# A change to a kernel

A Trainium2 kernel in raw Bass. Each change is traced through the code before it is run; then its result is given, and at the end why.

## The inputs

From the reference program:

~~~python
D_MODEL = 1024
BATCH = 1
SEQ = 2048
DEPTH = 1
DEC_BATCH = 8
DEC_SEQ = 16
PAST_LEN = 128
CHUNK = 64
D_MIX = D_MODEL
D_A = D_MIX // 2
D_B = D_MIX - D_A
N_GROUPS_A = 4
GROUP_DIM_A = D_A // N_GROUPS_A
GMLP_CHUNK = 128
N_HEADS_B = 8
HEAD_DIM_B = D_B // N_HEADS_B
LEFT_CHUNKS = 8
BAND = (LEFT_CHUNKS + 1) * CHUNK
MAX_REL = 128
N_REL = 2 * MAX_REL + 1
D_IN = 3 * D_A + 4 * D_B
ALPHA = (2 * DEPTH) ** 0.25
BETA = (8 * DEPTH) ** -0.25
LN_EPS = 1e-5
kernel_name = "hybrid_gmlp_bandattn_stream_step"
_drawn_inputs = setup_inputs
def setup_inputs(seed: int = 0) -> dict:
    key = jax.random.key(seed)
    ks = jax.random.split(key, 13)
    kv_past = min(LEFT_CHUNKS * CHUNK, PAST_LEN)
    def nrm(k, shape):
        return jax.random.normal(k, shape, jnp.float32)
    return {
        'x_prompt': nrm(ks[0], (BATCH, SEQ, D_MODEL)),
        'x_sample': nrm(ks[1], (DEC_BATCH, DEC_SEQ, D_MODEL)),
        'cache_k': nrm(ks[2], (DEPTH, DEC_BATCH, kv_past, N_HEADS_B, HEAD_DIM_B)),
        'cache_v': nrm(ks[3], (DEPTH, DEC_BATCH, kv_past, N_HEADS_B, HEAD_DIM_B)),
        'w_in': nrm(ks[4], (DEPTH, D_MODEL, D_IN)) * (D_MODEL ** -0.5),
        'w_sgu': nrm(ks[5], (DEPTH, N_GROUPS_A, GMLP_CHUNK, GMLP_CHUNK)) * (GMLP_CHUNK ** -0.5),
        'b_sgu': 1.0 + 0.1 * nrm(ks[6], (DEPTH, N_GROUPS_A, GMLP_CHUNK)),
        'ln_v_g': 1.0 + 0.1 * nrm(ks[7], (DEPTH, D_A)),
        'ln_v_b': 0.02 * nrm(ks[8], (DEPTH, D_A)),
        'rel_bias': 0.2 * nrm(ks[9], (DEPTH, N_HEADS_B, N_REL)),
        'w_out': nrm(ks[10], (DEPTH, D_MIX, D_MODEL)) * (D_MIX ** -0.5 * BETA),
        'ln_g': 1.0 + 0.1 * nrm(ks[11], (DEPTH, D_MODEL)),
        'ln_b': 0.02 * nrm(ks[12], (DEPTH, D_MODEL)),
    }
def setup_inputs(seed=0):
    import zlib
    import numpy as np
    out = dict(_drawn_inputs(seed))
    spreads = {}
    factors = {'b_sgu': 4.051, 'ln_v_b': 2.957, 'rel_bias': 8.0, 'ln_b': 2.906}
    for name, (base, spread) in spreads.items():
        noise = np.random.default_rng([zlib.crc32(name.encode()), seed]).standard_normal(out[name].shape)
        drawn = base * np.exp(spread * noise) if base else spread * noise
        out[name] = __import__('jax').numpy.asarray(drawn.astype(out[name].dtype))
    for name, factor in factors.items():
        out[name] = (out[name] * factor).astype(out[name].dtype)
    return out
~~~

## The kernel

This version passes the check below. Parts that the changes do not touch are left out, as marked.

~~~python
import numpy as np
import concourse.bass as bass
from concourse import mybir
from contextlib import ExitStack
P = 128
D = 1024
KC = D // P
HK = KC // 2
SEQ = 2048
SB, SN = 8, 16
T = SEQ + SB * SN
TILES = T // P
PTILES = SEQ // P
GRP = 4
HD = 64
HEADS = 8
PAST = 128
SKEYS = PAST + SN
WIN = 640
CLIP = 128
REL = 6 * P
KEEP = 512
NEAR = 320
ALPHA = 2.0 ** 0.25
EPS = 1e-5
QSCALE = -(HD ** -0.5)
MASKED = 3.0e38
KR = 6
TAIL = 4
IDLE_PRODUCTS = 11
HALF_S = SB * SN // 2
# ... lines 32 to 34 left out
WIDTH = [512, 576]
# ... lines 36 to 39 left out
NP = len(PAIRS)
OPS = 7
ALL_PAIRS = PASSES * NP
SUM_OF = [0, 2, 0, 1, 0, 3, 2]
FINAL = [(0, 0), (1, 1), (1, 0), (0, 1)]
# ... lines 45 to 59 left out
def unit_of(n):
    pas, kind, g0 = pair_of(n // 4)
    dg, tb = FINAL[n % 4]
    return pas, kind, g0 + dg, tb
NUNITS = 4 * ALL_PAIRS
def counted(kinds):
    out = {}
    for n in range(NUNITS):
        if unit_of(n)[1] in kinds:
            out[n] = len(out) + 1
    return out
U_COUNT = counted(("u",))
ZA_COUNT = counted(("za",))
HANDED = counted(("z", "za", "q", "k"))
U_UNITS = list(U_COUNT)
def stores():
    place, count, turn = {}, [0] * 4, 0
    def staged(event, slots, each):
        place[event] = [(s, count[s]) for s in slots]
        for s in slots:
            count[s] += each
    for event in EVENTS:
        if event[0] == "va":
            staged(event, [2 + event[1] % 2], 2 if event[1] == TILES - 1 else 1)
        elif event[0] == "v":
            if event[1] in (0, V_MID):
                place["before", event[1]] = list(count)
            staged(event, [event[1] % 4 if event[1] >= V_MID else 2 + event[1] % 2], 1)
            turn = 0
        elif event[2] >= 3:
# ... lines 90 to 107 stand in the diff
    m, p = divmod(step, OPS)
    pas = m // NP
    first, last = pas * NP * OPS, (pas + 1) * NP * OPS
    out = []
    if step - first in FIRST_IN:
        out += [("op", pas * NP, FIRST_IN[step - first])]
    b, p_b = divmod(step - LAG, OPS)
    if step - LAG >= first and b + 1 < (pas + 1) * NP:
        out.append(("op", b + 1, p_b))
    return out + [("piece", pas + 1, j) for j in PIECES_IN.get(last - step, ())]
# ... lines 118 to 124 left out
    for pas in range(PASSES):
# ... lines 126 to 176 left out
UNITS = [(t, p) for t in range(PTILES) for p in range(GRP)]
# ... lines 178 to 198 left out
def key_runs(t):
# ... lines 200 to 203 left out
    first = (t - 4) % KR
    n = 2 if KR - first in (1, 2) else 3
    return [(first, n, 512 - n * P), ((first + n) % KR, 5 - n, 512)]
def score_columns(t):
    return (key_runs(t)[0][2], 512 if t == 2 else key_tiles(t) * P)
def skewed(s_skew, heads, queries, past, keys):
    first = WIN - 1 - past
    flat = s_skew.rearrange("h i m -> h (i m)")[heads, first:first + queries * REL]
    return flat.rearrange("h (i m) -> i h m", m=REL)[:, :, 0:keys]
def hybrid_stream_step(nc, x, x_t, x_tiles, w_tok, w_pair, w_o, w_sgu, b_sgu, ln_v_g, ln_v_b, ln_v_cols, rel_rev, ln_g, ln_b,
                       cache_k, cache_v, y_out, v_all, k_tail, gv_out):
# ... lines 215 to 218 left out
    with ctx:
        def dram(name, shape, dt=f32):
            return nc.dram_tensor(name, shape, dt).ap()
# ... lines 222 to 229 stand in the diff
        s_skew = dram("s_skew", [HEADS, P, REL + 1])
        base = -(-nc.sbuf_base // 64) * 64
        def at(name, offset, shape, dt=f32):
            return nc.alloc_sbuf_tensor_at(name, [P, *shape], dt, offset=base + offset)
        x_slot = 8 * HK * WIDTH[1]
        xo_h = [[at(f"xo_h{a}_{p}", x_slot * X_SLOT[a][p], [HK, n], f32r) for p in range(OPS)] for a, n in enumerate(WIDTH)]
        xo_l = [[at(f"xo_l{a}_{p}", x_slot * X_SLOT[a][p] + 4 * HK * n, [HK, n], f32r) for p in range(OPS)]
                for a, n in enumerate(WIDTH)]
        xo_f = [[at(f"xo_f{a}_{p}", x_slot * X_SLOT[a][p] + 4 * HK * n, [HK, n]) for p in range(OPS)]
                for a, n in enumerate(WIDTH)]
        lnvg, lnvb, bs, wt, wts = (at(name, x_slot * j + 8 * HK * WIDTH[0], shape) for j, (name, shape) in enumerate((
            ("lnvg", [512]), ("lnvb", [512]), ("bs", [GRP, P]), ("wt", [GRP, P]), ("wts", [GRP, P]))))
        copy_at = 8 * HK * WIDTH[1] * OPS
        copies = [at(f"copy{j}", copy_at + 4 * WIDTH[1] * i, [WIDTH[1]]) for j, i in enumerate((1, 0, 2))]
# ... lines 244 to 256 left out
        st = [at(f"st{s}", st_at + 4 * WIDTH[1] * s, [WIDTH[1]]) for s in range(4)]
        mixb_at = st_at + 16 * WIDTH[1]
        mixb = [at(f"mixb{s}", mixb_at + 4 * WIDTH[1] * s, [WIDTH[1]]) for s in range(2)]
        rel = at("rel", mixb_at, [512])
        cs_at = mixb_at + 8 * WIDTH[1]
        cs = [at(f"cs{s}", cs_at + 4 * WIDTH[1] * s, [WIDTH[1]]) for s in range(2)]
# ... lines 263 to 265 left out
        xt_h = [at(f"xt_h{b}", a, [HK, P], f32r) for b, a in enumerate(xt_at)]
        xt_l = [at(f"xt_l{b}", a + 2048, [HK, P], f32r) for b, a in enumerate(xt_at)]
        xt_f = [at(f"xt_f{b}", a + 2048, [HK, P]) for b, a in enumerate(xt_at)]
        here = cs_at + 8 * WIDTH[1]
# ... lines 270 to 274 left out
        stats_v, mv_v, rstd_v = at("stats_v", here + 96, [6]), at("mv_v", here + 128, [2]), at("rstd_v", here + 160, [1])
        shift_v, spare = at("shift_v", here + 256, [1]), at("spare", here + 192, [1])
        v_cols = at("v_cols", here + 224, [2 * GRP])
# ... lines 278 to 285 stand in the diff
        low, den, rden = (at(name, x_at[1] + 32256 + 64 * j, [SLOTS + 1]) for j, name in enumerate(("low", "den", "rden")))
        stats_o = at("stats_o", x_at[1] + 32448, [12])
        mv = [at(f"mv_o{s}", x_at[1] + 32512 + 64 * s, [2]) for s in range(2)]
        rstd = [at(f"rstd_o{s}", x_at[1] + 32640 + 64 * s, [1]) for s in range(2)]
        shift = [at(f"shift{s}", x_at[1] + 32672 + 64 * s, [1]) for s in range(2)]
        v = [at(f"v{s}", a, [512])
             for s, a in enumerate((mixb_at, mixb_at + 2048, cs_at, cs_at + 2048, x_at[2] + 20480, u_at + 5632))]
        wo_h = [at("wo_h0", x_at[2], [KC, 512], f32r), at("wo_h1", x_at[4], [KC, 512], f32r)]
        z = [at(f"z{s}", x_at[2] + 16384 + 2048 * s, [GRP, P]) for s in range(2)]
        wo_l = [at("wo_l0", x_at[3], [KC, 512], f32r), at("wo_l1", ring_at, [KC, 512], f32r)]
        wo_raw = [at("wo_raw0", x_at[3], [KC, 512]), at("wo_raw1", ring_at, [KC, 512])]
        yh = [at(f"yh{s}", x_at[3 + s] + 16384, [KC, P], f32r) for s in range(2)]
        yl = [at(f"yl{s}", x_at[3 + s] + 20480, [KC, P], f32r) for s in range(2)]
        yr = [at(f"yr{s}", x_at[3 + s] + 20480, [KC, P]) for s in range(2)]
        r = [at(f"r{s}", ring_at + 16384 + 4096 * s, [D]) for s in range(2)]
        gain, offset = at("gain", ring_at + 24576, [D]), at("offset", ring_at + 28672, [D])
# ... lines 302 to 311 left out
        s_ps = [ctx.enter_context(nc.psum_tensor(f"s_ps{h}", [P, 1024], f32)) for h in range(2)]
        pt_both = ctx.enter_context(nc.psum_tensor("pt_ps", [P, 2, 8, HD], f32))
# ... lines 314 to 341 left out
        xt_loaded = [[sem(f"xt_loaded{b}_{h}") for h in range(2)] for b in range(3)]
# ... lines 343 to 363 left out
        handed = sem("handed")
        u_gelu = sem("u_gelu")
        finished = sem("finished")
        za_scaled = sem("za_scaled")
        st_stored = [sem(f"st_stored{s}") for s in range(4)]
# ... lines 369 to 373 left out
        vn_ready = sem("vn_ready")
        mix_done = sem("mix_done")
        mix_copied = sem("mix_copied")
# ... lines 377 to 383 stand in the diff
        y_loaded = [sem(f"y_loaded{s}") for s in range(2)]
        r_loaded = [sem(f"r_loaded{s}") for s in range(2)]
        bias_loaded = sem("bias_loaded")
# ... lines 387 to 392 left out
        scored = sem("scored")
# ... lines 394 to 427 left out
        s_turned = sem("s_turned")
        s_copied = sem("s_copied")
        s_weighed = sem("s_weighed")
# ... lines 431 to 437 stand in the diff
            return held[:, m % 2, 0:WIDTH[0]] if SPLIT[pas] == 1 else held[:, :, 0:WIDTH[pas] // 2]
        def wide(held, pas):
            held = held[:, 0:WIDTH[pas]]
            return held if SPLIT[pas] == 1 else held.rearrange("p (c j) -> p c j", c=2)
        def unit_sum(n):
            pas, kind, _, tb = unit_of(n)
            return u[FINAL[n % 4][0]][tb] if kind == "u" or pas and kind == "k" else cs[n % 2]
        def key_slots(rows, i, first, count):
# ... lines 446 to 452 stand in the diff
            return s_ps[0][:, 0:512] if V_CYCLES + half > NU // 2 and half % 2 else out_ps[:]
        def out_free(half):
            return half - 1 if V_CYCLES + half > NU // 2 else half
# ... lines 456 to 461 left out
        def _(sp):
# ... lines 463 to 471 left out
            def load_xo(kc):
                for p, at_k, tb in ((0, kc, 0), (4, kc, 1), (6, HK + kc, 1), (3, HK + kc, 0)):
                    t0 = BLOCK_AT[0][tb]
                    sp.dma_start(xo_f[0][p][:, kc, :], x_t[:, at_k, t0:t0 + WIDTH[0]]).then_inc(xo_loaded[kc], 16)
            def load_xb(p):
                j = (0, 4, 3, 6).index(p)
                t0 = BLOCK_AT[1][j % 2]
                sp.dma_start(xo_f[1][p][:], x_t[:, HK * (j // 2):HK * (j // 2) + HK, t0:t0 + WIDTH[1]]).then_inc(xb_loaded[j], 16)
            def store_mix(t):
                sp.wait_ge(mix_copied, t + 1)
                s = STAGED["va", t][0][0]
                held = st[s][:, 0:512].rearrange("p (g t) -> p g t", g=GRP)
                if t < PTILES:
                    t0 = t * P + (HALF_S if t >= 12 else 0)
                    sp.dma_start(s_mix[:, :, t0:t0 + P].rearrange("g c t -> c g t"), held).then_inc(st_stored[s], 16)
                else:
                    for tb in range(2):
                        t0 = BLOCK_AT[1][tb] + KEEP
                        sp.dma_start(s_mix[:, :, t0:t0 + HALF_S].rearrange("g c t -> c g t"),
                                     held[:, :, tb * HALF_S:(tb + 1) * HALF_S]).then_inc(st_stored[s], 16)
            def load_mixb(j):
                pas, _, g, tb = unit_of(U_UNITS[j])
                t0 = BLOCK_AT[pas][tb]
                sp.dma_start(mixb[j % 2][:, 0:WIDTH[pas]], s_mix[g, :, t0:t0 + WIDTH[pas]]).then_inc(mixb_loaded[j % 2], 16)
            def store_unit(n):
                pas, kind, g, tb = unit_of(n)
                if kind == "u":
                    return
# ... lines 500 to 511 stand in the diff
                    if pas and kind in ("z", "za"):
                        dst = (s_z if kind == "z" else s_y)[PTILES, :, g, tb * HALF_S:(tb + 1) * HALF_S]
# ... lines 514 to 522 stand in the diff
                    if j + 2 < len(U_UNITS) and j + 2 not in (8, 9):
                        sp.wait_ge(u_mixed, j + 1)
                        load_mixb(j + 2)
            def store_v(t):
                s = STAGED["v", t][0][0]
# ... lines 528 to 535 stand in the diff
                sp.dma_start(v[t % KR][:], v_all[t * P:t * P + P, :]).then_inc(v_loaded[t % 2], 16)
            def load_z(t):
                sp.dma_start(z[t % 2][:], s_z[t]).then_inc(z_loaded[t % 2], 16)
            def load_y(n):
# ... lines 540 to 562 left out
            for t in range(TILES):
# ... lines 564 to 585 left out
                if t == 13:
                    for last in (6, 7):
                        s, stored = STAGED["va", last][0]
                        sp.wait_ge(st_stored[s], 16 * (stored + 1))
# ... lines 590 to 592 left out
            for pas in range(PASSES):
                for m in range(NP * pas, NP * pas + NP):
                    for p in range(OPS):
# ... lines 596 to 613 left out
                            mixb_after(4 * m - 2 + p)
                        if m == NP - 1 and p in (3, 5, 6):
                            sp.wait_ge(proj_done, DONE["f", m, p - 1])
                            load_xb({3: 4, 5: 0, 6: 6}[p])
# ... lines 618 to 624 stand in the diff
                sp.wait_ge(added, 4 * NP * (pas + 1))
                store_unit(4 * NP * (pas + 1) - 1)
                if pas == 0:
                    for t in range(V_MID // 2):
                        store_v(t)
                    for last in (TILES - 2, TILES - 1):
                        s, stored = STAGED["va", last][0]
                        sp.wait_ge(st_stored[s], 16 * (stored + 1 + (last == TILES - 1)))
# ... lines 633 to 641 left out
            for s in range(4):
                sp.wait_ge(st_stored[s], 16 * STAGED["before", V_MID][s])
# ... lines 644 to 656 left out
            for cycle in range(CYCLES + 2):
                t = cycle // 2
                if cycle % 2 == 0 and 1 <= t < PTILES - 1:
                    sp.wait_ge(scored, 2 * GRP * t)
# ... lines 661 to 690 left out
                for b in at_cycle(cycle, 3):
                    if b < SB - 1:
                        sp.wait_ge(s_weighed, b + 1)
                        load_values(b + 1)
# ... lines 695 to 701 stand in the diff
                    load_v(t + 1)
                    sp.wait_ge(gated, t)
                    load_z(t + 1)
                for b in at_cycle(cycle, 0):
# ... lines 706 to 715 left out
                if cycle == V_CYCLES:
                    load_keys(0)
                    sp.wait_ge(st_stored[3], 16 * STORES[3])
                    sp.wait_ge(st_stored[0], 16 * STORES[0])
                    load_values(0)
                    for h in range(HEADS):
                        src = skewed(s_skew, slice(h, h + 1), SN, PAST, SKEYS)[:, 0, :]
                        sp.dma_start(sbias[h * SN:(h + 1) * SN, :], src).then_inc(sbias_loaded, 16)
                    sp.dma_start(zs[:], s_z[TILES - 1]).then_inc(zs_loaded, 16)
                    sp.dma_start(gain[:], ln_g.partition_broadcast(P)).then_inc(ln_loaded, 16)
                    sp.dma_start(offset[:], ln_b.partition_broadcast(P)).then_inc(ln_loaded, 16)
            for n in range(TILES - 2, TILES):
                for part in range(2):
                    at_d = slice(D // 2 * part, D // 2 * (part + 1))
                    sp.wait_ge(last_ready, 2 * (n - POOL_TILES) + part + 1)
                    sp.dma_start(y_out[n * P:n * P + P, at_d], r[n % 2][:, at_d]).then_inc(r_stored[n % 2], 16)
            for s in range(2):
# ... lines 733 to 739 stand in the diff
                sp.wait_ge(st_stored[2 + s], 16 * STORES[2 + s])
        @block.gpsimd
        def _(pool):
# ... lines 743 to 750 left out
            def keep_past(m, held, need):
                pool.wait_ge(held, need)
# ... lines 753 to 755 left out
            def sum_x(j):
                p, kc = X_SUMS[0][j]
                out, first, second = {1: (1, 4, 0), 2: (2, 6, 1), 4: (4, 6, 4), 5: (5, 3, 2)}[p]
# ... lines 759 to 761 left out
                nc.gpsimd.tensor_tensor(xo_f[0][out][:, kc, :], xo_f[0][first][:, kc, :], xo_f[0][second][:, kc, :],
                                        ALU.subtract).then_inc(x_summed, 1)
            def sum_w(m, i):
# ... lines 765 to 777 left out
                if i == 1:
                    nc.gpsimd.tensor_tensor(s2[:], s1[:], a11[:], ALU.subtract).then_inc(w_summed, 1)
                if i == 2:
                    nc.gpsimd.tensor_tensor(a21[:], a11[:], a21[:], ALU.subtract).then_inc(w_summed, 1)
                if i == 3:
                    nc.gpsimd.tensor_tensor(s4[:], a12[:], s2[:], ALU.subtract).then_inc(w_summed, 1)
            def gate_u(n):
                if n not in U_COUNT:
                    return
                pas, _, _, tb = unit_of(n)
                j = U_COUNT[n] - 1
                held = unit_sum(n)[:, 0:WIDTH[pas]]
                pool.wait_ge(mixb_loaded[j % 2], 16 * (j // 2 + 1))
                pool.wait_ge(u_gelu, j + 1)
                nc.gpsimd.tensor_tensor(held, held, mixb[j % 2][:, 0:WIDTH[pas]], ALU.mult).then_inc(u_mixed, 1)
            for t in range(TILES):
# ... lines 794 to 800 left out
                nc.gpsimd.tensor_scalar(shift_v[:], mv_v[:, 0:1], rstd_v[:], -1.0,
                                        ALU.mult, ALU.mult).then_inc(shift_v_ready, 1)
# ... lines 803 to 808 left out
            for pas in range(PASSES):
                first = NP * pas
# ... lines 811 to 824 left out
            nc.gpsimd.memset(bias[HD:P, 0:HD], MASKED).then_inc(far_ready, 1)
# ... lines 826 to 834 left out
            for n in range(TILES):
# ... lines 836 to 839 left out
                if n < POOL_TILES:
                    pool.wait_ge(rstd_ready, n + 1)
                    nc.gpsimd.tensor_scalar(shift[n % 2][:], mv[n % 2][:, 0:1], rstd[n % 2][:], -1.0,
                                            ALU.mult, ALU.mult).then_inc(shifted, 1)
                    pool.wait_ge(centred, n + 1)
                    nc.gpsimd.tensor_tensor(r[n % 2][:], r[n % 2][:], gain[:], ALU.mult).then_inc(scaled, 1)
                    pool.wait_ge(scaled, n + 1)
                    nc.gpsimd.tensor_tensor(r[n % 2][:], r[n % 2][:], offset[:], ALU.add).then_inc(r_ready, 1)
        @block.scalar
        def _(act):
# ... lines 850 to 853 left out
            def w_high_part(what):
                if what[0] == "piece":
                    _, stage, j = what
                    act.wait_ge(piece_loaded[j], 16 * (stage + 1))
                    nc.scalar.activation(wp[:, j, 0, :], wp_raw[:, j, 1, :], ACT.Copy).then_inc(w_high, 1)
                    return
                _, m, p = what
# ... lines 861 to 870 left out
                nc.scalar.activation(wf[:, p, 0], operand[p][:], ACT.Copy).then_inc(w_high, 1)
            def xt_high_part(kind, t, h):
                b = xt_place(kind, t, h)
                act.wait_ge(xt_loaded[xt_signal(kind, t)][h], 16 * (xt_loads_before(kind, t) + 1))
                nc.scalar.activation(xt_h[b][:], xt_f[b][:], ACT.Copy).then_inc(xt_high, 1)
            def xo_high_part(a, kc, p):
# ... lines 877 to 885 left out
                nc.scalar.activation(xo_h[a][p][:, kc, :], xo_f[a][p][:, kc, :], ACT.Copy).then_inc(xo_high, 1)
            def copy_shared(i):
                act.wait_ge(q_part, i + 1)
                act.wait_ge(added, 4 * NP - (3, 1, 0, 0)[i])
                if i == 3:
                    act.wait_ge(finished, FINISHED[4 * NP - 2])
                nc.scalar.activation(shared[i][:, 0:512], v_ps[i], ACT.Copy).then_inc(q_copied, 1)
            def normalise_va(t):
                act.wait_ge(shift_v_ready, t + 1)
                nc.scalar.activation(st[t % 2][:, 0:512], st[t % 2][:, 0:512], ACT.Identity, bias=shift_v[:],
                                     scale=rstd_v[:]).then_inc(vn_ready, 1)
            def copy_sum(m, p):
# ... lines 898 to 905 left out
                nc.scalar.activation(wide(copies[p // 2], pas), sum_at(p, m), ACT.Copy).then_inc(copied, 1)
            def hand(n):
                pas, kind, g, tb = unit_of(n)
                held = unit_sum(n)[:, 0:WIDTH[pas]]
                act.wait_ge(added, n + 1)
                if kind == "u":
                    nc.scalar.activation(held, held, ACT.Gelu).then_inc(u_gelu, 1)
                    return
                s, stored = STAGED["unit", n][0]
                if stored:
                    act.wait_ge(st_stored[s], 16 * stored)
                out = st[s][:, 0:WIDTH[pas]]
                if kind in ("z", "za"):
                    nc.scalar.activation(out, held, ACT.Tanh, scale=0.5).then_inc(handed, 1)
                    return
                scale = QSCALE if kind == "q" else 1.0
# ... lines 922 to 928 stand in the diff
                act.wait_ge(st_stored[s], 16 * stored)
                nc.scalar.activation(st[s][:, 0:512], v_ps[t], ACT.Copy).then_inc(tile_evac, 1)
            for j in KO[:2]:
                load_piece(0, j)
            act.wait_ge(const_ready, 2)
            nc.scalar.activation(spare[:], eps[:], ACT.Copy)
# ... lines 935 to 946 left out
            for t in range(TILES):
# ... lines 948 to 958 left out
                nc.scalar.activation(st[t % 2][:, 0:512], tile_ps[t % 4], ACT.Gelu).then_inc(tile_evac, 1)
# ... lines 960 to 967 left out
            for pas in range(PASSES):
                first, last = NP * pas * OPS, NP * (pas + 1) * OPS
# ... lines 970 to 1034 left out
            def copy_turned(unit):
# ... lines 1036 to 1038 left out
                if n > 4:
                    act.wait_ge(turned, TURNED_BEFORE[unit] + 2)
                    for half in range(2):
                        held = pt[unit % 2][:, 8:10, HD * half:HD * half + HD]
                        nc.scalar.activation(held, fifth_ps[half].rearrange("p (g t) -> p g t", g=2), ACT.Copy).then_inc(pt_copied, 1)
# ... lines 1044 to 1047 left out
                held = pt[unit % 2][:, 0:m, :].rearrange("p g (h t) -> p h g t", h=2)
                nc.scalar.activation(held, pt_both[:, :, 0:m, :], ACT.Copy).then_inc(pt_copied, 1)
# ... lines 1050 to 1061 left out
            def place_stream(b):
# ... lines 1063 to 1067 left out
                nc.scalar.activation(kt[:, :, PAST:SKEYS], ks[:, :, at_b], ACT.Copy).then_inc(q_ready, 1)
                nc.scalar.activation(qd[0:HD, :, 0:SN], qs[0:HD, :, at_b], ACT.Copy).then_inc(q_ready, 1)
                nc.scalar.activation(qd[HD:P, :, SN:2 * SN], qs[HD:P, :, at_b], ACT.Copy).then_inc(q_ready, 1)
            def copy_stream(b):
                if b == 0:
                    act.wait_ge(st_stored[0], 16 * STORES[0])
# ... lines 1074 to 1076 left out
                nc.scalar.activation(pts[:, 0, :], s_ps[0][:, 0:P], ACT.Copy).then_inc(s_copied, 1)
                nc.scalar.activation(pts[0:SN, 1, :], s_ps[0][0:SN, P:2 * P], ACT.Copy).then_inc(s_copied, 1)
            def keep_sums(b):
# ... lines 1080 to 1082 left out
                nc.scalar.activation(so[:], o_ps[:, 0:P], ACT.Copy).then_inc(so_kept, 1)
            def y_high_part(n):
                act.wait_ge(y_loaded[n % 2], 16 * (n // 2 + 1))
                if n < PTILES:
                    act.wait_ge(gated, n + 1)
                    nc.scalar.activation(yh[n % 2][:], yr[n % 2][:], ACT.Copy).then_inc(y_high, 1)
                else:
                    act.wait_ge(ys_ready, 2 * SB)
                    nc.scalar.activation(yh[n % 2][:, GRP:KC, :], ysb[:], ACT.Copy)
                    nc.scalar.activation(yh[n % 2][:, 0:GRP, :], yr[n % 2][:, 0:GRP, :], ACT.Copy).then_inc(y_high, 1)
            def centre(n):
                act.wait_ge(shifted, n + 1)
                nc.scalar.activation(r[n % 2][:], r[n % 2][:], ACT.Identity, bias=shift[n % 2][:],
                                     scale=rstd[n % 2][:]).then_inc(centred, 1)
            def high_wo(j):
                h, k0 = j // 4, 2 * (j % 4)
                held = (slice(None), slice(k0, k0 + 2), slice(None))
                act.wait_ge(wo_loaded[j], 16)
                nc.scalar.activation(wo_h[h][held], wo_raw[h][held], ACT.Copy).then_inc(wo_high, 1)
# ... lines 1102 to 1143 left out
        def _(dve):
            def w_low_part(what):
                dve.wait_ge(w_high, BUILT[what])
                if what[0] == "piece":
                    j = what[2]
                    nc.vector.tensor_tensor(wp[:, j, 1, :], wp_raw[:, j, 1, :], wp[:, j, 0, :].bitcast(f32),
                                            ALU.subtract).then_inc(w_ready, 1)
                else:
                    p = what[2]
                    nc.vector.tensor_tensor(wf[:, p, 1], operand[p][:], wf[:, p, 0].bitcast(f32),
                                            ALU.subtract).then_inc(w_ready, 1)
            def sum_w(m, i):
# ... lines 1156 to 1162 left out
                if i == 1:
                    nc.vector.tensor_tensor(s2[:], s1[:], a11[:], ALU.subtract).then_inc(w_summed, 1)
                if i == 2:
                    nc.vector.tensor_tensor(a21[:], a11[:], a21[:], ALU.subtract).then_inc(w_summed, 1)
                if i == 3:
                    nc.vector.tensor_tensor(s4[:], a12[:], s2[:], ALU.subtract).then_inc(w_summed, 1)
            def xt_low_part(kind, t, h):
# ... lines 1170 to 1174 left out
                nc.vector.tensor_tensor(xt_l[b][:], xt_f[b][:], xt_h[b][:].bitcast(f32),
                                        ALU.subtract).then_inc(xt_ready, 1)
            def xo_low_part(a, kc, p):
                dve.wait_ge(xo_high, x_pieces(a, kc, p))
                dve.wait_ge(x_summed, sums_before_low(a, kc, p))
                nc.vector.tensor_tensor(xo_l[a][p][:, kc, :], xo_f[a][p][:, kc, :], xo_h[a][p][:, kc, :].bitcast(f32),
                                        ALU.subtract).then_inc(xo_ready, 1)
            def sum_xb(p):
                out, first, second = {1: (1, 4, 0), 2: (2, 6, 1), 4: (4, 6, 4), 5: (5, 3, 2)}[p]
# ... lines 1184 to 1187 left out
                for kc in range(HK):
# ... lines 1189 to 1191 left out
                    nc.vector.tensor_tensor(xo_f[1][out][:, kc, :], xo_f[1][first][:, kc, :], xo_f[1][second][:, kc, :],
                                            ALU.subtract).then_inc(x_summed, 1)
            def add_sums(m, p):
# ... lines 1195 to 1198 left out
                    dve.wait_ge(rel_stored, 32)
                if n == 4 * NP:
                    dve.wait_ge(x_summed, 32)
                    dve.wait_ge(xo_ready, x_pieces(1, HK - 1, 5))
# ... lines 1203 to 1209 stand in the diff
                                        wide(copies[COPY_OF[p - 3]], pas), ALU.add).then_inc(added, 1)
            def add_shared(t):
                s, stored = STAGED["v", t][0]
                dve.wait_ge(proj_done, DONE["v", t])
                dve.wait_ge(q_copied, 4)
                dve.wait_ge(tile_evac, tile_number("v", t) - 1)
                dve.wait_ge(st_stored[s], 16 * stored)
                nc.vector.tensor_tensor(st[s][:, 0:512], v_ps[t], shared[t - 4][:, 0:512], ALU.add).then_inc(tile_evac, 1)
            def finish_unit(n):
                pas, kind, _, tb = unit_of(n)
                if kind == "u":
                    return
                src = unit_sum(n)[:, 0:WIDTH[pas]]
                held = st[STAGED["unit", n][0][0]][:, 0:WIDTH[pas]]
                dve.wait_ge(handed, HANDED[n])
                if kind == "z":
                    nc.vector.scalar_tensor_tensor(out=held, in0=held, scalar=1.0, in1=src, op0=ALU.add,
                                                   op1=ALU.mult).then_inc(finished, 1)
                if kind == "za":
                    nc.vector.scalar_tensor_tensor(out=held, in0=held, scalar=1.0, in1=src, op0=ALU.add,
                                                   op1=ALU.mult).then_inc(za_scaled, 1)
                    dve.wait_ge(za_scaled, ZA_COUNT[n])
                    dve.wait_ge(u_mixed, ZA_COUNT[n])
# ... lines 1233 to 1245 stand in the diff
            nc.vector.tensor_copy(xt_h[b][:], xt_f[b][:]).then_inc(first_high, 1)
            w_low_part(("piece", 0, KO[0]))
            for t in range(2):
# ... lines 1249 to 1257 left out
            def evacuate_mix(t):
                s, stored = STAGED["va", t][0]
                dve.wait_ge(mix_done, t + 1)
                dve.wait_ge(mix_b_ready, GRP if t < PTILES else 2 * GRP)
                if stored:
                    dve.wait_ge(st_stored[s], 16 * stored)
                for g in range(GRP):
                    at_g = slice(g * P, (g + 1) * P)
# ... lines 1266 to 1269 left out
            for t in range(TILES):
# ... lines 1271 to 1288 left out
                if t == 1:
                    dve.wait_ge(cols_loaded, 32)
                    dve.wait_ge(row_sums, 2)
                    for g in range(GRP):
                        nc.vector.scalar_tensor_tensor(out=mix_b[:, g, :], in0=row_ps[0][:, g * P:(g + 1) * P],
                                                       scalar=v_cols[:, GRP + g:GRP + g + 1], in1=bs[:, g, :],
                                                       op0=ALU.mult, op1=ALU.add).then_inc(mix_b_ready, 1)
                    for g in range(GRP):
                        add, row = bs[:, g, 0:SN], row_ps[1][:, g * SN:(g + 1) * SN]
                        nc.vector.scalar_tensor_tensor(out=mix_bs[:, g, :].rearrange("p (b n) -> p b n", n=SN),
# ... lines 1299 to 1301 left out
                                                       op0=ALU.mult, op1=ALU.add).then_inc(mix_b_ready, 1)
                if t == 3:
# ... lines 1304 to 1307 left out
                    nc.vector.tensor_scalar(rel_in[0:HEADS, :], rel_in[0:HEADS, :], far[0:HEADS, :], -1.0,
                                            ALU.subtract, ALU.mult).then_inc(rel_shifted, 1)
            for pas in range(PASSES):
                first, last = NP * pas * OPS, NP * (pas + 1) * OPS
                for step in range(first, last):
# ... lines 1313 to 1315 left out
                    if (m, p) == (0, 5):
                        dve.wait_ge(lnv_loaded, 32)
                        dve.wait_ge(vn_ready, TILES)
                        nc.vector.tensor_tensor(cs[1][:, 0:512], st[0][:, 0:512], lnvg[:], ALU.mult).then_inc(gv_scaled, 1)
# ... lines 1320 to 1363 left out
            def add_bias(unit, h):
# ... lines 1365 to 1368 left out
                if t >= 2:
                    first, block0 = (0, 0) if t >= 4 else ((384, 64) if t == 2 else (P, 64))
                    held = bias[:, first:first + n // 2]
                    b = bass.AP(held.tensor, held.offset, [held.ap[0], [near + block0 - first, 2], [1, n // 2]])
                    src = s_ps[h][:, c0:c0 + n].rearrange("p (a b) -> p a b", a=2)
                    out = prob[s][:, 0:n].rearrange("p (a b) -> p a b", a=2)
                else:
                    b, src, out = bias[:, near + NEAR - n:near + NEAR], s_ps[h][:, 0:n], prob[s][:, 0:n]
                dve.wait_ge(scored, 2 * unit + h + 1)
# ... lines 1378 to 1380 left out
            def add_stream_bias(b):
                if b == 0:
                    dve.wait_ge(sbias_loaded, 16 * HEADS)
                    dve.wait_ge(st_stored[0], 16 * STORES[0])
# ... lines 1385 to 1391 left out
            def normalise(unit, h):
                if not 0 <= unit < NU:
                    return
                t, _ = UNITS[unit]
                lo, n = P if t == 2 else 0, score_columns(t)[1]
                s, count = slot(unit, h), 2 * unit + h + 1
                dve.wait_ge(expd, count)
                nc.vector.reciprocal(rden[:, s:s + 1], den[:, s:s + 1]).then_inc(rden_ready, 1)
                dve.wait_ge(rden_ready, count)
                nc.vector.tensor_scalar(prob[s][:, lo:n], prob[s][:, lo:n], rden[:, s:s + 1], None,
                                        ALU.mult).then_inc(normed, 1)
# ... lines 1403 to 1415 left out
            def gate_stream(b):
# ... lines 1417 to 1422 left out
                for h in range(2):
                    rows = slice(HD * h, HD * h + HD)
# ... lines 1425 to 1462 left out
            def low_wo(j):
                h, k0 = j // 4, 2 * (j % 4)
                held = (slice(None), slice(k0, k0 + 2), slice(None))
# ... lines 1466 to 1514 left out
        def _(pe):
# ... lines 1516 to 1669 left out
            def scores(unit):
# ... lines 1671 to 1673 left out
                if p == 0:
                    pe.wait_ge(qk_loaded[t % 2], 32 * (t // 2 + 1))
# ... lines 1676 to 1686 left out
                        pe.wait_ge(s_copied, 2 * (b + 1))
                    for b in at_cycle(unit // 2, 3):
                        pe.wait_ge(ys_ready, 2 * (b + 1))
                runs = key_runs(t)
# ... lines 1691 to 1704 stand in the diff
                pe.wait_ge(biased, 4 * cycle + 2)
                for p in range(GRP):
                    last = nc.tensor.matmul(s_ps[0][2 * SN * p:2 * SN * (p + 1), 0:SKEYS], qd[:, p, :], kt[:, p, :],
                                            start=True, stop=True)
                last.then_inc(s_scored, 1)
            def turn(unit):
                if not 0 <= unit < NU:
                    return
                t, _ = UNITS[unit]
                nk = key_tiles(t)
                pe.wait_ge(normed, 2 * unit + 2)
                if has_fifth(unit):
# ... lines 1717 to 1719 left out
                    for h in range(2):
                        for half in range(2):
                            rows = slice(HD * half, HD * half + HD)
                            last = nc.tensor.transpose(fifth_ps[half][:, HD * h:HD * h + HD],
                                                       prob[slot(unit, h)][rows, 4 * P:5 * P], ident[rows, rows])
                            if h == 1:
                                last.then_inc(turned, 1)
# ... lines 1727 to 1731 left out
                for i in range(blocks):
                    b, h = i // 2, i % 2
                    for half in range(2):
                        rows = slice(HD * half, HD * half + HD)
                        last = nc.tensor.transpose(pt_both[:, half, i, :], prob[slot(unit, h)][rows, lo + b * P:lo + (b + 1) * P],
                                                   ident[rows, rows])
                        if i == blocks - 1:
                            last.then_inc(turned, 1)
            def turn_stream(b, cycle):
                pe.wait_ge(s_normed, b + 1)
                pe.wait_ge(biased, 4 * cycle + 2)
                nc.tensor.transpose(s_ps[0][:, 0:P], prob_s[:, 0:PAST], ident[:]).then_inc(s_turned, 1)
                nc.tensor.transpose(s_ps[0][0:SN, P:2 * P], prob_s[:, PAST:SKEYS], ident[:]).then_inc(s_turned, 1)
            def weigh(unit):
# ... lines 1746 to 1759 left out
                for b in range(nk):
                    for h in range(2):
                        last = nc.tensor.matmul(o_ps[64 * h:64 * h + 64, p * P:(p + 1) * P],
# ... lines 1763 to 1765 left out
                last.then_inc(weighed, 1)
            def weigh_stream(b, cycle):
# ... lines 1768 to 1770 left out
                for src, vals in ((pts[:, 0, :], vc), (pts[0:SN, 1, :], vnew)):
                    n = PAST if vals is vc else SN
                    for g in range(GRP):
                        cols = slice(2 * SN * g, 2 * SN * (g + 1))
                        last = nc.tensor.matmul(o_ps[cols, 0:P], src[:, cols], vals[0:n, g * P:(g + 1) * P],
                                                start=vals is vc, stop=vals is vnew, skip_group_check=True,
                                                tile_position=(0, 2 * SN * g))
                last.then_inc(s_weighed, 1)
            def turn_back(b, cycle):
                pe.wait_ge(so_kept, b + 1)
                pe.wait_ge(biased, 4 * cycle + 2)
                nc.tensor.transpose(s_ps[1][:, P:2 * P], so[:], ident[:]).then_inc(so_back, 1)
            def project_out(n, h, c0, c1):
# ... lines 1784 to 1793 left out
                for c in range(c0, c1):
                    for a, (y, w) in enumerate(((yh, wo_h), (yh, wo_l), (yl, wo_h))):
                        last = nc.tensor.matmul(out_bank(half), y[n % 2][:, c, :], w[h][:, c, :],
                                                start=c == 0 and a == 0, stop=c == KC - 1 and a == 2)
                if c1 == KC:
                    last.then_inc(out_done, 1)
# ... lines 1800 to 1866 left out
~~~

## The check

Each version is built for the chip and then run in the instruction-level simulator with its race detector on. The run must end, and the outputs must be finite and agree with the reference within bounds. A version can fail by a data race, a semaphore race, a deadlock, NaN or inf, wrong values, a read of memory that it has not written, or a refusal by the build. The simulator fills memory that was never written with NaN and refuses most reads of bytes that still belong to an earlier tile.

## Change 1, to the kernel above

~~~diff
--- before.py
+++ after.py
@@ -90,18 +90,17 @@
             n = 4 * event[1] + event[2] - 3
             pas, kind = unit_of(n)[:2]
             if kind != "u":
-                n_slots = 2 if kind in "qk" else 1
-                staged(("unit", n), [(turn + j) % 4 for j in range(n_slots)], 2 if pas and kind in ("z", "za") else 1)
-                turn += n_slots
+                staged(("unit", n), [turn % 4], 2 if pas and kind in ("z", "za") else 1)
+                turn += 1
     return place, count
 STAGED, STORES = stores()
 def k_tail_stores():
-    out, count = {}, [0, 0]
+    out, count = {}, [0] * 4
     for n in range(NUNITS):
         pas, kind, _, tb = unit_of(n)
         if pas and kind == "k":
-            count[n % 2] += 1 + tb
-            out[n] = count[n % 2]
+            count[n % 4] += 1 + tb
+            out[n] = count[n % 4]
     return out, count
 KT_AFTER, KT_ALL = k_tail_stores()
 def step_builds(step):
@@ -222,8 +221,8 @@
         def sem(name):
             return ctx.enter_context(nc.semaphore(name))
         s_mix = dram("s_mix", [GRP, P, T])
-        s_q = dram("s_q", [PTILES, P, 2, GRP, P])
-        s_k = dram("s_k", [PTILES, P, 2, GRP, P])
+        s_q = dram("s_q", [PTILES, P, GRP, P])
+        s_k = dram("s_k", [PTILES, P, GRP, P])
         s_z = dram("s_z", [TILES, P, GRP, P])
         s_y = dram("s_y", [TILES, P, GRP, P])
         s_rel = dram("s_rel", [HEADS, REL])
@@ -278,8 +277,8 @@
         here += 288
         slab = ctx.enter_context(nc.sbuf_tensor("slab", [P, (here + base - nc.sbuf_base) // 4], f32))
         x_at = [0, 32768, 65536, 90112, 114688]
-        q = [at(f"q{s}", x_at[0] + 4096 * s, [2 * GRP, P], f32r) for s in range(2)]
-        k = at("k", x_at[0] + 8192, [KR, 2 * GRP, P], f32r)
+        q = [at(f"q{s}", x_at[0] + 2048 * s, [GRP, P]) for s in range(2)]
+        k = at("k", x_at[0] + 4096, [KR, GRP, P])
         bias = at("bias", x_at[1], [2 * NEAR + HEADS * NEAR])
         prob = [at(f"prob{s}", x_at[1] + 12800 + 2560 * s, [WIN]) for s in range(SLOTS)]
         pt = [at("pt0", x_at[1] + 27136, [10, P]), at("pt1", u_at, [10, P])]
@@ -377,7 +376,7 @@
         mixb_loaded = [sem(f"mixb_loaded{s}") for s in range(2)]
         u_mixed = sem("u_mixed")
         ya_full = sem("ya_full")
-        kf_stored = [sem(f"kf_stored{s}") for s in range(2)]
+        kf_stored = [sem(f"kf_stored{s}") for s in range(4)]
         qk_loaded = [sem(f"qk_loaded{s}") for s in range(2)]
         v_loaded = [sem(f"v_loaded{s}") for s in range(2)]
         z_loaded = [sem(f"z_loaded{s}") for s in range(2)]
@@ -431,7 +430,7 @@
         so_kept = sem("so_kept")
         so_back = sem("so_back")
         ys_ready = sem("ys_ready")
-        FINISHED = counted(("z", "q", "k"))
+        FINISHED = counted(("z",))
         LAST_F = DONE["f", ALL_PAIRS - 1, OPS - 1]
         def sum_at(p, m):
             held, pas = sums[SUM_OF[p]], m // NP
@@ -446,7 +445,7 @@
             if first + count <= KR:
                 return k[rows, first:first + count, i, :]
             held = k[rows, first, i, :]
-            return bass.AP(held.tensor, held.offset, [held.ap[0], [(1 - KR) * 2 * GRP * P, 2], [1, P]])
+            return bass.AP(held.tensor, held.offset, [held.ap[0], [(1 - KR) * GRP * P, 2], [1, P]])
         def slot(unit, h):
             return (2 * unit + h) % SLOTS
         def out_bank(half):
@@ -500,12 +499,14 @@
                 tile0 = BLOCK_TILE[pas][tb]
                 if kind == "za":
                     sp.wait_ge(ya_full, ZA_COUNT[n])
+                elif kind in "qk":
+                    sp.wait_ge(handed, HANDED[n])
                 else:
                     sp.wait_ge(finished, FINISHED[n])
-                for a, (s, _) in enumerate(STAGED["unit", n]):
+                for s, _ in STAGED["unit", n]:
                     held = st[s][:, 0:KEEP].rearrange("c (t j) -> c t j", j=P)
                     if kind in "qk":
-                        dst = (s_q if kind == "q" else s_k)[tile0:tile0 + 4, :, a, g, :]
+                        dst = (s_q if kind == "q" else s_k)[tile0:tile0 + 4, :, g, :]
                     else:
                         dst = (s_z if kind == "z" else s_y)[tile0:tile0 + 4, :, g, :]
                     sp.dma_start(dst.rearrange("t c j -> c t j"), held).then_inc(st_stored[s], 16)
@@ -514,9 +515,9 @@
                         sp.dma_start(dst, st[s][:, KEEP:WIDTH[1]]).then_inc(st_stored[s], 16)
                 if n in KT_AFTER:
                     sp.dma_start(k_tail[g, :, KEEP + tb * HALF_S:KEEP + (tb + 1) * HALF_S],
-                                 unit_sum(n)[:, KEEP:WIDTH[1]]).then_inc(kf_stored[n % 2], 16)
+                                 unit_sum(n)[:, KEEP:WIDTH[1]]).then_inc(kf_stored[n % 4], 16)
                     if tb:
-                        sp.dma_start(k_tail[g, :, 0:KEEP], unit_sum(n)[:, 0:KEEP]).then_inc(kf_stored[n % 2], 16)
+                        sp.dma_start(k_tail[g, :, 0:KEEP], unit_sum(n)[:, 0:KEEP]).then_inc(kf_stored[n % 4], 16)
             def mixb_after(n):
                 if n in U_COUNT:
                     j = U_COUNT[n] - 1
@@ -528,8 +529,8 @@
                 sp.wait_ge(tile_evac, tile_number("v", t))
                 sp.dma_start(v_all[t * P:t * P + P, :], st[s][:, 0:512]).then_inc(st_stored[s], 16)
             def load_qk(t):
-                sp.dma_start(q[t % 2][:].bitcast(f32), s_q[t].rearrange("c a g j -> c (a g) j")).then_inc(qk_loaded[t % 2], 16)
-                sp.dma_start(k[:, t % KR].bitcast(f32), s_k[t].rearrange("c a g j -> c (a g) j")).then_inc(qk_loaded[t % 2], 16)
+                sp.dma_start(q[t % 2][:], s_q[t]).then_inc(qk_loaded[t % 2], 16)
+                sp.dma_start(k[:, t % KR], s_k[t]).then_inc(qk_loaded[t % 2], 16)
             def load_v(t):
                 s, before = STAGED["v", t][0]
                 sp.wait_ge(st_stored[s], 16 * (before + 1))
@@ -618,7 +619,7 @@
                         if m == ALL_PAIRS - 1 and p == 1:
                             sp.wait_ge(ya_full, len(ZA_COUNT))
                             sp.wait_ge(u_mixed, len(U_UNITS))
-                            for s in range(2):
+                            for s in range(4):
                                 sp.wait_ge(kf_stored[s], 16 * KT_ALL[s])
                             for h in range(2):
                                 load_xt("v", V_SPLIT, h)
@@ -695,7 +696,7 @@
                 if cycle % 2 == 1 and 1 <= t < PTILES - 1:
                     sp.wait_ge(weighed, GRP * t)
                     if t == 1:
-                        for s in range(2):
+                        for s in range(4):
                             sp.wait_ge(kf_stored[s], 16 * KT_ALL[s])
                     if t == 3:
                         sp.wait_ge(ya_full, len(ZA_COUNT))
@@ -733,7 +734,7 @@
                 n_stores = sum(2 if n >= TILES - 2 else 1 for n in range(s, TILES, 2))
                 sp.wait_ge(r_stored[s], 16 * n_stores)
             sp.wait_ge(gv_stored, 16)
-            for s in range(2):
+            for s in range(4):
                 sp.wait_ge(kf_stored[s], 16 * KT_ALL[s])
             for s in range(2):
                 sp.wait_ge(st_stored[s], 16 * STORES[s])
@@ -922,7 +923,7 @@
                 if pas:
                     nc.scalar.activation((qs if kind == "q" else ks)[:, g, tb * HALF_S:(tb + 1) * HALF_S],
                                          held[:, KEEP:WIDTH[1]], ACT.Copy, scale=scale)
-                nc.scalar.activation(out.bitcast(f32r), held, ACT.Copy, scale=scale).then_inc(handed, 1)
+                nc.scalar.activation(out, held, ACT.Copy, scale=scale).then_inc(handed, 1)
             def copy_v(t):
                 s, stored = STAGED["v", t][0]
                 act.wait_ge(proj_done, DONE["v", t])
@@ -1203,7 +1204,7 @@
                 if n == 5:
                     dve.wait_ge(gv_stored, 16)
                 if n - 4 in KT_AFTER and n in KT_AFTER:
-                    dve.wait_ge(kf_stored[n % 2], 16 * KT_AFTER[n - 4])
+                    dve.wait_ge(kf_stored[n % 4], 16 * KT_AFTER[n - 4])
                 dve.wait_ge(proj_done, DONE["f", m, p])
                 dve.wait_ge(copied, 3 * m + (1 if p == 3 else 3))
                 nc.vector.tensor_tensor(wide(unit_sum(n), pas), sum_at(p, m) if p != 4 else sum_at(1, m),
@@ -1233,13 +1234,6 @@
                     nc.vector.scalar_tensor_tensor(out=held, in0=held, scalar=0.5,
                                                    in1=u[FINAL[n % 4][0]][tb][:, 0:WIDTH[pas]],
                                                    op0=ALU.mult, op1=ALU.mult).then_inc(ya_full, 1)
-                if kind in "qk":
-                    s_low, stored = STAGED["unit", n][1]
-                    if stored:
-                        dve.wait_ge(st_stored[s_low], 16 * stored)
-                    nc.vector.scalar_tensor_tensor(out=st[s_low][:, 0:WIDTH[pas]].bitcast(f32r), in0=src,
-                                                   scalar=QSCALE if kind == "q" else 1.0, in1=held,
-                                                   op0=ALU.mult, op1=ALU.subtract).then_inc(finished, 1)
             nc.vector.memset(st[3][:, 0:P], 1.0).then_inc(warm_ready, 1)
             b = xt_place("va", 0, 0)
             dve.wait_ge(xt_loaded[xt_signal("va", 0)][0], 16)
@@ -1691,14 +1685,12 @@
                 for first, count, at_c in runs:
                     if at_c == 512 and has_fifth(unit - 2):
                         pe.wait_ge(pt_copied, COPIES_BEFORE[unit - 2] + 2)
-                    for i, (a, c) in enumerate(((0, 0), (0, 1), (1, 0))):
-                        for h in range(2):
-                            rows = slice(HD * h, HD * h + HD)
-                            last = nc.tensor.matmul(s_ps[h][:, at_c:at_c + count * P], q[t % 2][rows, a * GRP + p, :],
-                                                    key_slots(rows, c * GRP + p, first, count),
-                                                    start=i == 0, stop=i == 2)
-                            if i == 2 and first == runs[-1][0] and at_c == runs[-1][2]:
-                                last.then_inc(scored, 1)
+                    for h in range(2):
+                        rows = slice(HD * h, HD * h + HD)
+                        last = nc.tensor.matmul(s_ps[h][:, at_c:at_c + count * P], q[t % 2][rows, p, :],
+                                                key_slots(rows, p, first, count), start=True, stop=True)
+                        if first == runs[-1][0] and at_c == runs[-1][2]:
+                            last.then_inc(scored, 1)
             def stream_scores(b, cycle):
                 pe.wait_ge(k_loaded, 16 * (b + 1))
                 pe.wait_ge(q_ready, 3 * (b + 1))
~~~

### Trace

1. Hunks in order.
   - `stores()`: a q or k unit takes one slot `turn % 4` instead of two.
   - `k_tail_stores()`: four counters indexed `n % 4`.
   - `s_q`, `s_k`: the high/low axis is dropped, giving `[PTILES, P, GRP, P]`.
   - `q`, `k` in SBUF: f32, half the size, `k` now at `x_at[0] + 4096`.
   - `kf_stored`: four semaphores.
   - `FINISHED`: z only.
   - `key_slots`: wrap step `(1 - KR) * GRP * P`.
   - `store_unit`: q/k wait on `handed`; index `a` gone; tail stores increment `kf_stored[n % 4]`.
   - `load_qk`: plain copies.
   - Three SP loops on `kf_stored` run over `range(4)`.
   - `hand`: writes f32, no f32r bitcast.
   - `add_sums`: waits on `kf_stored[n % 4]`.
   - `finish_unit`: the q/k low-part block removed, with its `st_stored` wait and its `finished` increment.
   - `scores`: three f32r products become one f32 product.

2. Slots. Does each count match the DMAs issued? For q/k, `for s, _ in STAGED["unit", n]` now has one entry, so one store and `+16` on `st_stored[s]`. The second store is under `if pas and kind in ("z", "za")`, matching the 2 counted there. The slots of four consecutive staged units are 0,1,2,3. The fifth returns to slot 0 with `stored` equal to that slot's running total, and ACT waits for `16 * stored` before writing. `STAGED["before", V_MID]` and `STORES` come from the same counts. Counts agree.

3. Who writes the staged q/k bytes before the store? ACT: `nc.scalar.activation(out, held, ACT.Copy, scale=scale).then_inc(handed, 1)`. SP waits `handed >= HANDED[n]`. `HANDED` counts z, za, q, k in n order, and `hand` increments once for each of these and returns early for u. ACT is strict FIFO by the Trainium skill's PSUM page, so the n-th count means unit n's write finished. The DVE write to a second slot no longer exists. The `qs`/`ks` copy carries no increment but precedes the counted one on ACT, as before.

4. Reuse of `cs[n % 2]`. ACT reads `held` for unit n and DVE's `add_sums` overwrites it for n+2. Did the removed block carry the guard? In `finish_unit`, `dve.wait_ge(handed, HANDED[n])` stands above the branches on kind and is kept, so for q/k DVE still waits for ACT's read. The removed `dve.wait_ge(st_stored[s_low], ...)` guarded only a DVE write that is also gone. The placing of `finish_unit` calls is in left-out lines and is unchanged. The guard survives.

5. `finished`. It is now incremented only in the z branch, and `FINISHED = counted(("z",))`, so values run 1..16 for two pairs of z in each of two passes. SP uses `FINISHED[n]` only in the `else` arm, reached by z alone, because u returns, za waits `ya_full`, and q/k wait `handed`.

6. The other lookup is `act.wait_ge(finished, FINISHED[4 * NP - 2])` in `copy_shared`. Would it be a missing key? It needs unit 4*NP-2, in the last pair of pass 0, to be z. `PAIRS` is left out. The printed lines narrow it. At `m == ALL_PAIRS - 1 and p == 1` SP waits for all of `ya_full`, `u_mixed` and `kf_stored`, so u, za and k are complete before the last pair of pass 1. With `NP = len(PAIRS)` used for both passes, the last pair is q or z. Z is consumed latest (at gating), but nothing printed excludes q. This stays the main open point.

7. `kf_stored`. Tail units are k in pass 1, two pairs, eight units. FINAL gives tb 0,1,0,1 for n%4 = 0..3, so each unit counts 1,2,1,2 and `KT_ALL = [2,4,2,4]`. The stores increment 1 DMA for tb 0 and 2 for tb 1, all on `n % 4`. `unit_sum(n)` is one of four distinct `u` buffers, also one per `n % 4`. `add_sums` of the second pair waits for `16 * KT_AFTER[n-4]` = 16 or 32, which is everything issued so far on that semaphore, so no later DMA can fill the count. The DMA page of the Trainium skill warns about in-flight DMAs sharing a semaphore. Under the old parity split, unit n-2's stores shared it; now they do not. The three SP waits cover all four, including the end. No printed line keeps a two-element range.

8. DRAM and SBUF shapes. `dst = s_q[tile0:tile0+4, :, g, :]`, rearranged to `c t j`, is [128,4,128], equal to `held`. `load_qk` moves `s_q[t]` [128,4,128] into `q[t % 2]` [128,4,128], and `s_k[t]` into `k[:, t % KR]` [128,4,128]. Both are f32 on both sides, so no cast, and each load is +16: the two give `32 * (t // 2 + 1)` as `scores` waits.

9. Addresses. `q0` 0..2048, `q1` 2048..4096, `k` 4096..16384 relative to `x_at[0]`. Formerly the two spanned 0..32768. The new span lies wholly in x slot 0 (18432 bytes) and below `lnvg`-type arrays at 16384. The old t=0 load touched 0..4096 and 8192..12288 of the same slot. Does 4096..6144 now get written earlier than before? It was `q1`, now `k0`; it belongs to the same x operand area whose readers had to finish before the t=0 load. The waits before the first load are left out, so no fault can be shown.

10. `key_slots` wrap. `first = 5, count = 2`: base is slot 5, row i; step is -5*512 elements, landing on slot 0, row i. A slot is GRP*P = 512 elements. Correct. A count without wrap uses `k[rows, first:first+count, i, :]`, with i = p in 0..3, inside GRP.

11. `scores`. Operands are `q[rows, p, :]` and `k`, both f32, K = 64, moving at most 512 columns, into f32 PSUM. Full f32 products already run in `stream_scores`, and transposes with 64-row slices run on f32 `prob`, so the form is legal here. Each run starts and stops itself. For t >= 4 the first run ends at column 512 and the second begins there, so two banks, and the `first_mm` of one clears nothing the other still accumulates. Heads write different `s_ps`. `scored` rises once for h=0 and once for h=1 on the last run, two per unit, and h=0's earlier run precedes it in issue order; the tensor-engine page states matmuls complete in program order. DVE's `2 * unit + h + 1` fits.

12. Precision. The old sum of high×high, high×low and low×high approximated the f32 product; a direct f32 product is no worse. `QSCALE` is still applied once, in `hand`.

13. Deadlock. ACT's slot wait concerns a unit four staged units back, where q/k formerly used up two slots each, so the waits are looser. SP waits on `handed`, which comes earlier than the old `finished`. No new cycle appears.

14. Weighing. No printed step shows a certain fault. The riskiest new access is SP's read of `st[s]` for q/k after ACT's write, closed by `sp.wait_ge(handed, HANDED[n])`. The remaining doubt is the `FINISHED[4 * NP - 2]` key and unseen uses of `kf_stored`. The forecast is that the version passes.

Verdict before the run: it passes the check (chance of passing: 82 in 100).

### Result

The version passed the check.

## Why change 1 passed

A near version failed with a semaphore race:

~~~text
SemaphoreRace: DVE (I-4810) waits for semaphore $179 kf_stored0 >= 16, which can be met by SP (I-519) (incremented it to 16) and also by SP (I-526) (incremented it to 32): on hardware the wait may pass after either.
~~~

From that version to this one (the hunks that bear on the fault; 3 others are left out):

~~~diff
--- before.py
+++ after.py
@@ -96,10 +96,10 @@
 STAGED, STORES = stores()
 def k_tail_stores():
-    out, count = {}, [0, 0]
+    out, count = {}, [0] * 4
     for n in range(NUNITS):
         pas, kind, _, tb = unit_of(n)
         if pas and kind == "k":
-            count[n % 2] += 1 + tb
-            out[n] = count[n % 2]
+            count[n % 4] += 1 + tb
+            out[n] = count[n % 4]
     return out, count
 KT_AFTER, KT_ALL = k_tail_stores()
@@ -377,5 +377,5 @@
         u_mixed = sem("u_mixed")
         ya_full = sem("ya_full")
-        kf_stored = [sem(f"kf_stored{s}") for s in range(2)]
+        kf_stored = [sem(f"kf_stored{s}") for s in range(4)]
         qk_loaded = [sem(f"qk_loaded{s}") for s in range(2)]
         v_loaded = [sem(f"v_loaded{s}") for s in range(2)]
@@ -516,7 +516,7 @@
                 if n in KT_AFTER:
                     sp.dma_start(k_tail[g, :, KEEP + tb * HALF_S:KEEP + (tb + 1) * HALF_S],
-                                 unit_sum(n)[:, KEEP:WIDTH[1]]).then_inc(kf_stored[n % 2], 16)
+                                 unit_sum(n)[:, KEEP:WIDTH[1]]).then_inc(kf_stored[n % 4], 16)
                     if tb:
-                        sp.dma_start(k_tail[g, :, 0:KEEP], unit_sum(n)[:, 0:KEEP]).then_inc(kf_stored[n % 2], 16)
+                        sp.dma_start(k_tail[g, :, 0:KEEP], unit_sum(n)[:, 0:KEEP]).then_inc(kf_stored[n % 4], 16)
             def mixb_after(n):
                 if n in U_COUNT:
@@ -1205,5 +1205,5 @@
                     dve.wait_ge(gv_stored, 16)
                 if n - 4 in KT_AFTER and n in KT_AFTER:
-                    dve.wait_ge(kf_stored[n % 2], 16 * KT_AFTER[n - 4])
+                    dve.wait_ge(kf_stored[n % 4], 16 * KT_AFTER[n - 4])
                 dve.wait_ge(proj_done, DONE["f", m, p])
                 dve.wait_ge(copied, 3 * m + (1 if p == 3 else 3))
~~~

The easiest place to break is the DVE wait in `add_sums` that protects a k buffer from being overwritten while its tail store still reads it.

Before the change, SP stored a k unit after `sp.wait_ge(finished, FINISHED[n])`, and DVE made that increment in `finish_unit`. A later store on the same parity was thus tied to DVE's `finish_unit`; the placing of the calls is left out. Change 1 makes SP wait on `handed`, an ACT increment.

With `n % 2`, units with n%4 = 0 and 2 both increment `kf_stored0`, counting 1 and then 2. DVE's wait for 16 can be met by the first store (16) or by the second (32). The message says this: I-519 to 16, I-526 to 32; that these are those two units' stores is likely.

With `n % 4` each buffer has its own semaphore. The wait asks for 16 (tb 0) or 32 (tb 1), the whole total issued so far. The next increment there is unit n's own store, which needs `handed`, hence `act.wait_ge(added, n + 1)`, hence the guarded DVE add. The message gives the deciding rule; the Trainium skill's DMA page warns likewise about in-flight DMAs sharing a semaphore.

The trace in hindsight. The forecast was right. Step 7 decided it: it recounted `KT_ALL = [2,4,2,4]`, the waits of 16 or 32, and noted that unit n-2's stores no longer share the semaphore. It did not spell out the `handed`/`added` chain that holds back the next store. Step 13 saw that `handed` "comes earlier than the old `finished`" but tested only deadlock, and step 14 named the staged read as riskiest instead.

Steps 6 and 9 rested on left-out lines. The pass settles step 6: `FINISHED[4 * NP - 2]` exists, so that unit is z. It also found no fault in step 9's earlier use of 4096..6144 in the simulator; a chip is not run.

To carry over. When a store's gate or its staging slots change, recheck every wait on that store's completion semaphore: a second store sharing it may be ordered behind neither the wait nor the increments that the wait counts.
